# A change to a kernel

A Trainium2 kernel in raw Bass. Each change is traced through the code before it is run; then its result is given, and at the end why.

## The inputs

From the reference program:

~~~python
D_MODEL = 1024
BATCH = 1
SEQ = 512
DEPTH = 2
DEC_BATCH = 8
DEC_SEQ = 8
PAST_LEN = 4096
PAGE_SIZE = 128
HEAD_DIM = 64
H_A = 8
H_B = 8
H_C = D_MODEL // HEAD_DIM
D_A = H_A * HEAD_DIM
D_B = H_B * HEAD_DIM
D_C = H_C * HEAD_DIM
LORA_W = 64
LORA_A = 64
LORA_G = 128
RW_SPLITS = (D_A, 2 * D_A, 3 * D_A, 3 * D_A + LORA_W, 3 * D_A + LORA_W + LORA_A)
RW_COLS = 3 * D_A + LORA_W + LORA_A + LORA_G
FOX_COLS = 3 * D_B + H_B
EVEN_COLS = RW_COLS + FOX_COLS
ODD_COLS = 3 * D_C
D_FF = 4 * D_MODEL
DIL_PAIRS = ((128, 1), (512, 4), (2048, 16))
MAX_WINDOW = max(w for w, _ in DIL_PAIRS)
Q_BLOCK = 128
ROPE_THETA = 10000.0
NORM_EPS = 1e-6
LNX_EPS = 64e-5
ATTN_SCALE = HEAD_DIM ** -0.5
N_EVEN = (DEPTH + 1) // 2
N_ODD = DEPTH // 2
f32 = jnp.float32
kernel_name = "rwkv7_fox_dilated_hybrid_step"
~~~

The reference program's inputs, by name, type and shape:

~~~text
x_prompt: float32 [1, 512, 1024]
x_sample: float32 [8, 8, 1024]
cache_fox_k: float32 [1, 320, 128, 8, 64]
cache_fox_v: float32 [1, 320, 128, 8, 64]
cache_fox_logf: float32 [1, 320, 128, 8]
state_rwkv_wkv: float32 [1, 8, 8, 64, 64]
state_rwkv_shift: float32 [1, 8, 1792]
state_dil_k: float32 [1, 8, 2048, 16, 64]
state_dil_v: float32 [1, 8, 2048, 16, 64]
page_table: int32 [8, 32]
c_prompt: float32 [1, 1024]
c_sample: float32 [8, 1024]
ada_w: float32 [2, 2, 1024, 3072]
ada_b: float32 [2, 2, 3072]
norm_pre: float32 [2, 2, 1024]
norm_post: float32 [2, 2, 1024]
mlp_up: float32 [2, 1024, 4096]
mlp_down: float32 [2, 4096, 1024]
ev_w_in: float32 [1, 1024, 3336]
ev_w_out: float32 [1, 1024, 1024]
rw_mu: float32 [1, 1792]
rw_w0: float32 [1, 512]
rw_w2: float32 [1, 64, 512]
rw_a0: float32 [1, 512]
rw_a2: float32 [1, 64, 512]
rw_g2: float32 [1, 128, 512]
rw_k_k: float32 [1, 512]
rw_k_a: float32 [1, 512]
rw_r_k: float32 [1, 8, 64]
rw_lnx_w: float32 [1, 512]
rw_lnx_b: float32 [1, 512]
fox_b_f: float32 [1, 8]
od_w_in: float32 [1, 1024, 3072]
od_w_out: float32 [1, 1024, 1024]
~~~

## The kernel

This version passes the check below. Parts that the changes do not touch are left out, as marked.

~~~python
from contextlib import ExitStack
import numpy as np
import concourse.bass as bass
from concourse import mybir
P = 128
D = 1024
KC = D // P
NPR = 512
NSEQ, NNEW = 8, 8
NDEC = NSEQ * NNEW
TOK = NPR + NDEC
HALF = TOK // 2
NTILE = NPR // P
HD = 64
DA = 512
RWC, FXC, ODC = 14, 12, 24
RW_COLS = RWC * P
PAGES, PAGE = 32, 128
FF = 4096
DILT = 10
WIN = 2048
SCALE = HD ** -0.5
NEG = -1e30
NW = 4
# ... lines 25 to 29 left out
F16 = mybir.dt.float16
# ... lines 31 to 36 left out
def shape_constants():
# ... lines 38 to 103 left out
    def pack(d):
        at, n = {}, 0
# ... lines 106 to 109 left out
    pair = {}
# ... lines 111 to 120 left out
    def __init__(self, eng, sem, start=0):
        self.eng, self.sem, self.base, self.n = eng, sem, start, 0
# ... lines 123 to 130 left out
def build_trunk(nc, I, O):
    top = ExitStack()
    count = [0]
    live = []
    def sem(name):
        count[0] += 1
        live.append(nc.alloc_semaphore(name=f"{name}_{count[0]}"))
        return live[-1]
# ... lines 139 to 152 left out
    def sb(scope, name, shape, dt=F32):
        count[0] += 1
        return scope.enter_context(nc.sbuf_tensor(f"{name}_{count[0]}", shape, dt))
    bank = [top.enter_context(nc.psum_tensor(f"bank{i}", [P, 512], F32)) for i in range(8)]
# ... lines 157 to 162 left out
    wring = [sb(top, f"wring{i}", [P, KC, P]) for i in range(NW)]
    cst = sb(top, "cst", [P, width(at_c)])
    C = {k: cst[:, o:o + n] for k, (o, n) in at_c.items()}
    mod = sb(top, "mod", [P, 96, 9])
    vec = sb(top, "vec", [P, 106])
    abT = sb(top, "abT", [P, 96])
    omka = sb(top, "omka", [P, 4])
    std = sb(top, "std", [P, TOK])
    rstd = sb(top, "rstd", [P, TOK])
    scT = sb(top, "scT", [P, KC, 32])
    pt_sb = sb(top, "pt_sb", [1, NSEQ * PAGES], I32)
# ... lines 174 to 181 stand in the diff
    passed = sem("passed")
    def wait_apart(eng, s, value):
        eng.wait_ge(s, value)
        eng.sem_inc(passed, 1)
# ... lines 186 to 216 left out
    def load_weights(eng, k, lo, hi):
        view, _, parts = segs[k]
        def one(i, s):
            u = place(k, s)
            wait_apart(eng, w_free, i * BODY + (u + 1))
            dst = wring[u % NW][:, :, :]
            if k in ADA:
                dst = dst.rearrange("p (a b) n -> p a (b n)", a=2)
# ... lines 225 to 234 left out
    def conditioning(subs, modrow):
# ... lines 236 to 241 left out
        def unit(pe, sub, s, out):
            w = wait_weights(pe, ADA[sub], 0, s).rearrange("p (a b) n -> p a (b n)", a=2)
            for g in range(4):
                a, half = g % 2, g // 2
# ... lines 246 to 286 left out
    def load_and_turn(decay):
        with ExitStack() as sc:
# ... lines 289 to 301 left out
            turned, c_turned, v_turned, vec_out, x_out, sig_ok, silu_ok, sct_ok = (
                sem(n) for n in ("turned", "c_turned", "v_turned", "vec_out", "x_out", "sig_ok", "silu_ok", "sct_ok"))
# ... lines 304 to 306 left out
            def as_rows(name, n):
                a = I[name]
                names = "abcd"[:len(a.shape)]
                return a.rearrange(f"{' '.join(names)} -> ({' '.join(names)})").rearrange("(c p) -> c p", p=P)
            pgc = sb(sc, "pgc", [P, 6 * P])
            pg16 = sb(sc, "pg16", [P, 6 * P], F16)
# ... lines 313 to 320 stand in the diff
                    sp.dma_start(crow[0:1, :], I["c_prompt"]).then_inc(c_in, 16)
                    sp.dma_start(crow[1:9, :], I["c_sample"]).then_inc(c_in, 16)
                    sp.dma_start(cst[:, :], I["cst_common"]).then_inc(cst_in, 16)
                    sp.dma_start(xrow[:, 0:4, :], I["x_prompt"][0].rearrange("(t p) n -> p t n", p=P)).then_inc(x_in, 16)
                    sp.dma_start(xrow[0:NDEC, 4, :], I["x_sample"].rearrange("b t n -> (b t) n")).then_inc(x_in, 16)
                    load_weights(sp, ADA[0], 0, NW)
                    sp.dma_start(pgc[:, :], I["cst_pages"]).then_inc(pg_in, 16)
                    stream(sp, ADA[0])
                @block.tensor
                def _(pe):
# ... lines 331 to 358 left out
                    def turn_pages(g, heads):
# ... lines 360 to 367 left out
                        for h in heads:
                            for b in range(4):
                                rows = slice(32 * b, 32 * b + 32)
                                v = lfp[g][rows, :].rearrange("p (j h) -> p h j", h=8)
                                last = nc.tensor.matmul(bank[b][:, h * 64:(h + 1) * 64], v[:, h, :], C["pages"][rows, :], start=True, stop=True,
                                                        tile_position=(32 * b, 0))
# ... lines 374 to 455 left out
                        cond["copy"](dve, nc.vector.tensor_copy, 0, c)
# ... lines 457 to 481 left out
    def dec(ap):
        return ap.rearrange("p (b t) -> p b t", b=NSEQ)
# ... lines 484 to 495 left out
    def inverse(dve, std_ok, done):
        for h in range(2):
            cols = slice(h * HALF, (h + 1) * HALF)
# ... lines 499 to 508 left out
    def renorm(sub, add, whole=False, root_known=False):
        high, rest = split_views(yT)
# ... lines 511 to 582 left out
    def mixed_split():
        high, rest = split_views(hT)
# ... lines 585 to 597 left out
    def project_gated(k, rhs, sub, before=None, sp_last=None):
# ... lines 599 to 631 left out
    def project_split(k, rhs, copy_act, copy_dve, after_pe=None, after_act=None, after_dve=None, on_pool=None, on_sp=None, act_done=None, single=False, before=None,
                      unrolled=False, sp_last=None, between=None, load=None):
        high, rest = rhs
# ... lines 635 to 760 left out
        project_gated(k, split_views(hT), sub, before=mixed_split(), sp_last=sp_last)
    def scaled_copies(dst, scale=1 / WSCALE):
        return (lambda e, oc, ps: nc.scalar.mul(chunk_at(dst, oc, 0, HALF), ps[:, 0:HALF], scale),
                lambda e, oc, ps: nc.vector.tensor_scalar(chunk_at(dst, oc, HALF, TOK), ps[:, 0:HALF], scale, None, ALU.mult))
    def chunk_at(dst, oc, lo, hi):
        if isinstance(dst, tuple):
            first, last, n = dst
            dst, oc = (first, oc) if oc < n else (last, oc - n)
        return dst[:, ds(oc, 1), lo:hi].rearrange("p a n -> p (a n)")
    def mlp(up, down, sub):
        with ExitStack() as sc:
            uT = sb(sc, "uT", [P, FF // P, TOK])
            high, rest = split_views(uT)
# ... lines 774 to 799 left out
    def turn_rows(jobs, extra=None):
        turned, a_out, d_out = sem("row_turned"), sem("row_a"), sem("row_d")
        groups = []
        for src, c0, n, rows in jobs:
# ... lines 804 to 850 left out
    def attend_prompt(npairs, qT, kT, vrows, chunk0, bias_of, scope, S, PT, late_mask=None, out_room=None, on_sp=None, on_pool=None):
# ... lines 852 to 856 left out
        score_ok, add_ok, max_ok, exp_ok, inv_ok, dg_ok, pt_ok, ptc_ok, sum_ok, o_ok, oc_ok = (
            sem(n) for n in ("score_ok", "add_ok", "max_ok", "exp_ok", "inv_ok", "dg_ok", "pt_ok", "ptc_ok", "sum_ok", "o_ok", "oc_ok"))
        scale_ok = sem("scale_ok")
        scored = lambda U, h: bank[2 * (U % 2) + h]
        turned = lambda v: bank[4 + v % 2]
        mixed, total = bank[6], bank[7]
        with nc.Block() as block:
# ... lines 864 to 950 left out
            def _(act):
# ... lines 952 to 960 left out
                def copy_turned(U):
                    pr, qt = divmod(U, 4)
                    for h in range(2):
                        v = 2 * U + h
                        act.wait_ge(pt_ok, v + 1)
                        if qt == 0 and pr >= 2:
                            act.wait_ge(o_ok, pr - 1)
                        nc.scalar.copy(PT[pr % 2][:, h, qt:4 * qt + 1:3, :],
                                       turned(v)[:, 0:P * (qt + 1)].rearrange("p (t q) -> p t q", q=P)).then_inc(ptc_ok, 1)
# ... lines 970 to 978 left out
            def _(pool):
                for U in range(NU):
                    pr, qt = divmod(U, 4)
# ... lines 982 to 984 left out
                    if qt == 0 and pr:
                        pool.wait_ge(sum_ok, pr)
# ... lines 987 to 993 stand in the diff
        N = NSEQ * nu
        NT_ = NSEQ * nt
        NG = nu // SG
        NP = -(-NG // 2)
        lo_of = lambda p: 2 * SG * p
        hi_of = lambda p: min(2 * SG * (p + 1), nu)
        end_of = lambda p: nu + E if p == NP - 1 else hi_of(p)
# ... lines 1001 to 1015 stand in the diff
            psm = sb(sc, "psm", [P, 2, NP, W])
            csum = sb(sc, "csum", [P, 2, W])
# ... lines 1018 to 1030 stand in the diff
            def v_home(t):
                x = t - LAST
                if VR <= x < VR + KR:
# ... lines 1034 to 1040 left out
            def take_v(eng, t):
                x = t - LAST
                if VR <= x < VR + KR:
                    eng.wait_ge(kt_ok, (NT_ - KR + x - VR + 1) * TU)
                elif x >= VR + KR:
                    eng.wait_ge(v_used, used_up_to(t - VR - KR))
                elif t >= VR:
                    eng.wait_ge(v_used, used_up_to(t - VR))
                dst, landed, _ = v_home(t)
                load_v(eng, t, dst, landed)
            with nc.Block() as block:
                @block.sync
                def _(sp):
                    for t in range(KR, NT_):
                        sp.wait_ge(kt_ok, (t - KR + 1) * TU)
# ... lines 1056 to 1070 left out
                def _(pe):
                    def turn(n):
                        t, part = divmod(n, TU)
# ... lines 1074 to 1102 stand in the diff
                        st, o = ST[s % 2], mixed[s % 2]
                        if u0 % (2 * SG) == 0:
                            pe.wait_ge(exp_ok, s * NP + u0 // (2 * SG) + 1)
                        if u0 == 0:
                            if s >= 2:
                                pe.wait_ge(o_out, (s - 1) * E)
                            else:
                                pe.wait_ge(clear, 2)
                        for u in range(u0, u0 + SG):
                            n = s * nu + u
                            t, part = divmod(n, TU)
# ... lines 1114 to 1119 left out
                        last.then_inc(v_used, 1)
                        if u0 + SG == nu:
                            for e in range(E):
                                for j in range(4):
                                    nc.tensor.matmul(o[32 * j:32 * j + 16, 256 * e:256 * e + P], st[:, nu + e, 16 * j:16 * j + 16],
                                                     VNEW[:, 512 * e + j * P:512 * e + (j + 1) * P], start=False, stop=(e == E - 1),
                                                     skip_group_check=E > 1)
                            pe.wait_ge(csum_ok, s + 1)
                            for e in range(E):
# ... lines 1129 to 1132 left out
                            last.then_inc(o_ok, 1)
                    for i in range(slots):
                        if i < N:
                            turn(i)
                        n = i - LAG
                        if 0 <= n < N:
# ... lines 1139 to 1144 stand in the diff
                    pe.wait_ge(o_out, NSEQ * E)
                    for v in range(NSEQ * E):
                        last = nc.tensor.transpose(bank[v // 4][:, (v % 4) * P:(v % 4) * P + P], OD[:, v, :], ident)
# ... lines 1148 to 1167 stand in the diff
                                    exponent(s, p)
                            if r == 2:
                                for p in range(NP // 2, NP):
# ... lines 1171 to 1192 stand in the diff
                    def new_part(s):
                        new = ST[s % 2][:, nu:nu + E, :].rearrange("p e c -> p (e c)")
                        nc.vector.memset(new[NDEC:P, :], NEG).then_inc(clear, 1)
                        dve.wait_ge(new_ok, s + 1)
                        nc.vector.tensor_tensor(new[0:NDEC, :].rearrange("p (h q) -> p h q", q=8), bank[4][0:NDEC, 0:W].rearrange("p (h q) -> p h q", q=8),
                                                new_bias_of(s), ALU.add).then_inc(new_out, 1)
                        dve.wait_ge(pmx_ok, (s + 1) * NP)
                        nc.vector.tensor_reduce(cmx[:, s % 2, :], pmx[:, s % 2, :, :].rearrange("p t c -> p c t"), AX.X, ALU.max).then_inc(cmx_ok, 1)
                        dve.wait_ge(new_out, s + 1)
# ... lines 1202 to 1204 left out
                    def less(s, p):
                        dve.wait_ge(amx_ok, s + 1)
                        v = ST[s % 2][:, lo_of(p):end_of(p), :].rearrange("p (t e) c -> p t (e c)", e=E)
                        nc.vector.tensor_tensor(v, v, amx[:, s % 2, :].unsqueeze(1).to_broadcast([P, (end_of(p) - lo_of(p)) // E, W]),
                                                ALU.subtract).then_inc(sub_ok, 1)
                    def part_sum(s, p):
# ... lines 1211 to 1213 left out
                        nc.vector.tensor_reduce(psm[:, s % 2, p, :].rearrange("p (e c) -> p e c", e=E),
                                                ST[s % 2][:, lo_of(p):end_of(p), :].rearrange("p (t e) c -> p e c t", e=E), AX.X, ALU.add).then_inc(psm_ok, 1)
                        if p == NP - 1:
                            dve.wait_ge(psm_ok, (s + 1) * NP)
                            if s >= 2:
                                dve.wait_ge(o_ok, s - 1)
                            nc.vector.tensor_reduce(csum[:, s % 2, :], psm[:, s % 2, :, :].rearrange("p t c -> p c t"), AX.X, ALU.add).then_inc(csum_ok, 1)
                    def normalise(s):
                        o = mixed[s % 2][:, :].rearrange("p (e c) -> p e c", c=256)
                        dve.wait_ge(o_ok, s + 1)
                        nc.vector.reciprocal(ainv[:, s % 2, :], o[:, 0:E, P]).then_inc(inv_ok, 1)
                        dve.wait_ge(inv_ok, s + 1)
                        for e in range(E):
                            nc.vector.tensor_scalar(OD[:, s * E + e, :], o[:, e, 0:P], ainv[:, s % 2, e:e + 1], None, ALU.mult).then_inc(o_out, 1)
# ... lines 1228 to 1241 stand in the diff
                                    less(s, p)
                            if r == 1:
                                for p in range(NP // 2, NP):
# ... lines 1245 to 1248 left out
                        if n >= 0 and n % nu == nu - 1:
                            normalise(n // nu)
                    dve.wait_ge(back_ok, 1)
                    for vb in range(2 * E):
                        nb = 4 // E
                        for half_ in range(E):
                            for hp in range(2):
                                c, col = chunk0 + 4 * half_, NPR + vb * nb * 8
                                src = bank[vb][64 * hp:64 * hp + 64, :].rearrange("d (b e j r) -> d e j b r", b=nb, e=E, j=4)[:, half_, :, :, 8 * hp:8 * hp + 8]
                                dst = yT[64 * hp:64 * hp + 64, c:c + 4, col:col + nb * 8].rearrange("d j (b q) -> d j b q", b=nb)
# ... lines 1259 to 1286 stand in the diff
            lfrows = sb(outer, "lfrows", [P, 5, 8])
            krows = sb(outer, "krows", [P, 5, 512])
            vT = sb(outer, "vT", [P, 4, TOK])
# ... lines 1290 to 1294 left out
            def load_page(cache):
                src = I[cache][0].rearrange("n p h d -> n p (h d)")
                def load(eng, n, dst, done):
                    for a in range(2):
                        page = eng.value_load(pt_sb[0:1, 2 * n + a:2 * n + a + 1], min_val=0, max_val=319)
                        eng.dma_start(dst[a:P:2, :], src[ds(page, 1), :, :].rearrange("a (p e) n -> (a p) (e n)", e=2)).then_inc(done, 16)
                return load
            load_k, load_v = load_page("cache_fox_k"), load_page("cache_fox_v")
# ... lines 1303 to 1308 left out
            def first_values(pool):
                for t in range(2):
                    load_v(pool, t, V_home[t], v_first[t])
            with ExitStack() as sc:
                qkT = sb(sc, "qkT", [P, 8, TOK])
                vrows = sb(sc, "vrows", [P, 5, 512])
                lf = std[0:8, :]
                t1, t2 = hT[0:8, 0, :], hT[0:8, 1, :]
                ncum = rstd[0:8, 0:NPR]
                minus = flat(hT)[0:8, 2 * TOK:2 * TOK + 8 * P].rearrange("p (h n) -> p h n", h=8)
# ... lines 1319 to 1325 stand in the diff
                        for h in range(2):
                            last = nc.tensor.matmul(bank[4 + h][0:8, 0:HALF], wf[:, k, :], hT[:, k, h * HALF:(h + 1) * HALF],
                                                    start=(k == 0), stop=(k == KC - 1))
                    last.then_inc(f_mm, 1)
                def f_sum(dve, done):
                    dve.wait_ge(f_mm, 1)
                    for h in range(2):
                        nc.vector.tensor_scalar(lf[:, h * HALF:(h + 1) * HALF], bank[4 + h][0:8, 0:HALF], bf_sb[:, 0:1], None, ALU.add).then_inc(z_ok, 1)
# ... lines 1334 to 1344 left out
                def f_scan(dve, done):
                    dve.wait_ge(z_ok, 3)
                    dve.wait_ge(e_ok, 3)
                    nc.vector.tensor_tensor(lf[:, :], t1[:, :], t2[:, :], ALU.subtract).then_inc(f_d, 1)
                    dve.wait_ge(f_d, 1)
                    nc.vector.tensor_tensor_scan(ncum[:, :], C["ones"][0:8, 0:1].to_broadcast([8, NPR]), lf[:, 0:NPR], 0.0, ALU.mult, ALU.add).then_inc(f_d, 1)
# ... lines 1351 to 1383 left out
                def act_extra(act):
                    nc.scalar.copy(split_views(hT)[0], split_views(yT)[0]).then_inc(moved, 1)
                def dve_extra(dve, a_out):
                    nc.vector.tensor_copy(split_views(hT)[1], split_views(yT)[1]).then_inc(moved, 1)
                    dve.wait_ge(a_out, 3)
                    nc.vector.tensor_copy(VNEW[0:NDEC, :], vrows[0:NDEC, 4, :]).then_inc(new_c, 1)
# ... lines 1390 to 1393 left out
                    nc.vector.tensor_tensor(nbias[:, :, :, :].rearrange("p b h q -> p b h q"),
                                            bank[5][0:NDEC, 0:8].unsqueeze(1).unsqueeze(3).to_broadcast([NDEC, NSEQ, 8, 8]),
                                            C["mask_new"][0:NDEC, :].rearrange("p (b q) -> p b q", b=NSEQ).unsqueeze(2).to_broadcast([NDEC, NSEQ, 8, 8]),
                                            ALU.add).then_inc(new_c, 1)
# ... lines 1398 to 1405 left out
                    store_tiles(sp, lfrows, O["fox_logf_p"], O["fox_logf_s"])
                turn_rows([(vT, 0, 4, lambda t: vrows[:, t, :]), (qkT, 4, 4, lambda t: krows[:, t, :])], {"pe": pe_extra, "dve": dve_extra, "act": act_extra, "sp": stores})
# ... lines 1408 to 1417 stand in the diff
            p = sb(sc, "p", [P, RWC, TOK])
# ... lines 1419 to 1424 stand in the diff
            early = sc.enter_context(ExitStack())
            later = sb(sc, "later", [P, 2048])
# ... lines 1427 to 1430 left out
            shT = sb(sc, "shT", [P, RWC, NSEQ])
# ... lines 1432 to 1437 left out
            dif, lerp, lst = sem("dif"), sem("lerp"), flat(bonus)[0:9, 0:RW_COLS]
            ends = sb(early, "ends", [P, RWC, 9])
            shrow = e[:, :, :, :].rearrange("p a b c -> p (a b c)")[0:NSEQ, 2 * TOK:2 * TOK + RW_COLS]
            dd = e[:, :, :, :].rearrange("p a b c -> p (a b) c")
            diff = lambda c: (d[:, c, :] if c < 12 else dd[:, c - 12, :])
            st_dif = Steps(nc.vector, dif)
# ... lines 1444 to 1449 stand in the diff
                    last = nc.tensor.transpose(bank[4][:, 8 * c:8 * c + 8], shrow[:, c * P:(c + 1) * P], ident[0:8, 0:8])
                last.then_inc(sh_t, 1)
# ... lines 1452 to 1457 left out
            def mix(dve, c):
# ... lines 1459 to 1467 left out
                nc.vector.scalar_tensor_tensor(pc, dc, vec[:, V_MU + c:V_MU + c + 1], pc, ALU.mult, ALU.add).then_inc(lerp, 1)
# ... lines 1469 to 1486 left out
            def copy_ends(act):
                for g in range(4):
                    n = 512 if g < 3 else 256
                    act.wait_ge(l_t, g + 1)
                    nc.scalar.copy(lst[:, g * 512:g * 512 + n], bank[4 + g][0:9, 0:n]).then_inc(l_o, 1)
# ... lines 1492 to 1498 left out
            halves = [(c, h, slice(h * HALF, (h + 1) * HALF)) for c in range(4) for h in range(2)]
            with nc.Block() as block:
# ... lines 1501 to 1508 left out
                def _(pe):
                    def lora_job(j):
                        kind, c = jobs[j]
                        pe.wait_ge(lo, j + 1)
                        r = slice(0, 64) if kind == 0 else slice(64, 128) if kind == 1 else slice(0, 128)
                        w = (lora, lora, g2)[kind][r, c * P:(c + 1) * P]
                        src = (tw, p[64:128, 12, :], tg)[kind]
# ... lines 1516 to 1521 stand in the diff
                        lora_job(j)
                        if j in group_behind:
                            cond["group"](pe, 1, group_behind[j])
                        if j == 3:
                            pe.wait_ge(kk2, 1)
                            for i, (c, h, cols) in enumerate(halves):
                                if i >= 2:
                                    pe.wait_ge(n1, i - 1)
                                nc.tensor.matmul(bank[6 + h][:, 0:HALF], C["blockones"], e[:, c, 0, cols], start=True, stop=True).then_inc(s1, 1)
# ... lines 1531 to 1537 left out
                    for i, (c, h, cols) in enumerate(halves):
                        if i >= 4:
                            pe.wait_ge(b_o, i - 3)
                        nc.tensor.matmul(bank[i % 4][:, 0:HALF], C["blockones"], bonus[:, c, cols], start=True, stop=True).then_inc(bs, 1)
# ... lines 1542 to 1545 left out
                def _(act):
                    def lora_out(j):
                        kind, c = jobs[j]
                        act.wait_ge(lm, j + 1)
                        for h in range(2):
                            ps, cols = bank[2 * (j % 2) + h][:, 0:HALF], slice(h * HALF, (h + 1) * HALF)
# ... lines 1552 to 1649 left out
            rr, ro, uu, uo, hh, ho, pm_ok, pm_o, e_ok, e_o, s_ok, s_o, y_ok, y_o, c_ok, o_ok = (
# ... lines 1651 to 1655 left out
            with nc.Block() as block:
# ... lines 1657 to 1660 left out
                def _(pe):
# ... lines 1662 to 1669 left out
                    def matrices(t):
                        for half in range(2):
# ... lines 1672 to 1676 left out
                            for pr in (2 * half, 2 * half + 1):
                                for j, v in enumerate((kdT, bdT)):
                                    for q, hp in ((0, 0), (1, 1), (0, 1), (1, 0)):
                                        if q in chunks(t):
                                            at = 256 * (pr % 2) + 128 * j
# ... lines 1682 to 1963 left out
            with nc.Block() as block:
# ... lines 1965 to 1971 left out
                def _(pe):
# ... lines 1973 to 1992 left out
                    for j in range(4):
                        for b in (2 * j, 2 * j + 1):
                            for a in range(4):
                                at = (b % 2) * 256 + a * 64
# ... lines 1997 to 2093 left out
                def _(dve):
# ... lines 2095 to 2098 left out
                    def spread(pr, m):
                        src = row[0:NDEC, 0, :] if m == 0 else nU
# ... lines 2101 to 2171 left out
                    for c in range(4):
                        nc.vector.tensor_scalar(y[:, c, new], y[:, c, new], vec[:, V_LW + c:V_LW + c + 1], vec[:, V_LB + c:V_LB + c + 1],
                                                ALU.mult, ALU.add).then_inc(scaled, 1)
                    dve.wait_ge(scaled, 9)
                    nc.vector.tensor_tensor(y[:, :, new], y[:, :, new], bonus[:, :, new], ALU.add).then_inc(plus, 1)
# ... lines 2177 to 2179 left out
            late.close()
            recycling(project_mixed)(EVOUT, 0, all_stored)
    def dilated():
# ... lines 2183 to 2189 stand in the diff
            K_home = [flat(vT)[:, i * 1024:(i + 1) * 1024] for i in range(4)]
            k_in = [sem(f"k_in{i}") for i in range(4)]
            oc_in = sem("oc_in")
            def load_tile(name):
                src = I[name][0].rearrange("b w h d -> b w (h d)")
                early = src.rearrange("b (g r) n -> b g r n", r=16)
                def load(eng, n, dst, done):
                    seq, tile = divmod(n, DILT)
# ... lines 2198 to 2201 left out
                    eng.dma_start(dst[:, :], a).then_inc(done, 16)
                return load
            load_k, load_v = load_tile("state_dil_k"), load_tile("state_dil_v")
            def first_reads(sp):
                for t in range(4):
                    load_k(sp, t, K_home[t], k_in[t])
                all_stored(sp)
            def load_consts(sp):
                sp.dma_start(odd_consts[:, :], I["cst_odd"]).then_inc(oc_in, 16)
            with ExitStack() as sc:
# ... lines 2212 to 2218 stand in the diff
                        load_weights(sp, k, s, s + 1)
                    load_weights(sp, ODOUT, 0, NW)
# ... lines 2221 to 2271 left out
                def stores(sp, a_out, d_out):
# ... lines 2273 to 2275 left out
                    store(sp, O["dil_v_s"], VNEW[0:NDEC, :])
# ... lines 2277 to 2280 left out
                turn_rows([(vT, 0, 8, lambda t: vrows[:, t, :] if t < NTILE else VNEW), (qkT, 8, 8, lambda t: krows[:, t, :] if t < NTILE else vrows[:, t, :])],
                          {"pe": lambda pe: cond["turn"](pe, 3), "act": lambda act: None, "dve": lambda dve, a_out: cond["finish"](dve, 3), "sp": stores})
                spare = flat(hT)
# ... lines 2284 to 2291 stand in the diff
        with ExitStack() as sc:
            rows = sb(sc, "orows", [P, 5, D])
            out = O["y_prompt"].rearrange("(t p) n -> p t n", p=P)
            with nc.Block() as block:
                @block.scalar
                def _(act):
                    roots(act, bank[4:6], std1)
                    for c in range(KC):
                        act.wait_ge(turned, c + 1)
                        nc.scalar.copy(rows[:, 0:NTILE, c * P:(c + 1) * P], bank[c % 2][:, :].rearrange("p (t n) -> p t n", t=NTILE)).then_inc(row_a, 1)
                        nc.scalar.copy(rows[0:NDEC, NTILE, c * P:(c + 1) * P], bank[2 + c % 2][0:NDEC, 0:P]).then_inc(smp_a, 1)
# ... lines 2303 to 2318 left out
                def _(sp):
                    for c in range(2, KC + 1, 2):
                        cols = slice((c - 2) * P, c * P)
# ... lines 2322 to 2326 left out
    with top:
        with ExitStack() as even:
            decay = sb(even, "decay", [P, NSEQ, 8, PAGES])
# ... lines 2330 to 2365 left out
~~~

## The check

Each version is built for the chip and then run in the instruction-level simulator with its race detector on. The run must end, and the outputs must be finite and agree with the reference within bounds. A version can fail by a data race, a semaphore race, a deadlock, NaN or inf, wrong values, a read of memory that it has not written, or a refusal by the build. The simulator fills memory that was never written with NaN and refuses most reads of bytes that still belong to an earlier tile.

## Change 1, to the kernel above

~~~diff
--- before.py
+++ after.py
@@ -174,8 +174,6 @@
     pt_col = sb(top, "pt_col", [P, 2], I32)
     bf_sb = sb(top, "bf_sb", [8, 1])
     wf = sb(top, "wf", [P, KC, 8])
-    lora = sb(top, "lora", [P, DA])
-    g2 = sb(top, "g2", [P, DA])
     ident = C["ident"]
     V_MU, V_W0, V_A0, V_KK, V_KA, V_RK, V_LW, V_LB, V_PRE, V_POST = 0, 14, 18, 22, 26, 30, 34, 38, 42, 74
     eps_rms, one_col, eps_lnx, tiny = (C["small"][:, j:j + 1] for j in range(4))
@@ -313,8 +311,7 @@
             small = [(prow[o:o + n, :], as_rows(name, n)) for name, o, n in rows]
             small += [(abrow[:, :], as_rows("ada_b", 96)), (pt_sb[:, :], I["page_table"].rearrange("(o b) p -> o (b p)", o=1)),
                       (bf_sb[:, :], I["fox_b_f"].rearrange("o h -> h o")),
-                      (wf[:, :, :], I["ev_w_in"][0].rearrange("(k p) n -> p k n", p=P)[:, :, RW_COLS + 1536:RW_COLS + 1544]),
-                      (lora[0:64, :], I["rw_w2"][0]), (lora[64:128, :], I["rw_a2"][0]), (g2[:, :], I["rw_g2"][0])]
+                      (wf[:, :, :], I["ev_w_in"][0].rearrange("(k p) n -> p k n", p=P)[:, :, RW_COLS + 1536:RW_COLS + 1544])]
             with nc.Block() as block:
                 @block.sync
                 def _(sp):
@@ -987,7 +984,6 @@
                     for h in range(2):
                         nc.gpsimd.tensor_scalar(DG[h][:, qt, :], ident, rinv[:, U % SR, h:h + 1], None, ALU.mult).then_inc(dg_ok, 1)
     def attend_past(nt, E, TU, KR, VR, LEAD, chunk0, Q, KNEW, VNEW, load_k, load_v, bias_of, new_bias_of, K_home, k_in, V_home=(), v_first=(), LANDED=16):
-        QB, QH, QL = Q
         SG = 4
         nu = nt * TU
         W = 64 * E
@@ -1001,15 +997,17 @@
         NB = 4
         LAG = 2
         VLAG = nu + LEAD
-        turned = [bank[i] for i in (0, 1, 6)]
+        BACK = LAG + 1
+        turned = [bank[0], bank[1]]
         scored = [bank[2], bank[3]]
+        backed = bank[6]
         mixed = [bank[5], bank[7]]
         NT = len(turned)
         with ExitStack() as sc:
             K = K_home
             V = list(V_home) + [sb(sc, f"vslot{i}", [P, 512 * TU]) for i in range(len(V_home), VR)]
-            KH = [sb(sc, f"KH{i}", [P, 512], F16) for i in range(NB)]
-            KL = [sb(sc, f"KL{i}", [P, 512], F16) for i in range(NB)]
+            KT = [sb(sc, f"KT{i}", [P, 512]) for i in range(NB)]
+            SQ = [sb(sc, f"SQ{i}", [P, 256]) for i in range(2)]
             ST = [sb(sc, f"ST{i}", [P, nu + E, 64]) for i in range(2)]
             pmx = sb(sc, "pmx", [P, 2, NP, W])
             cmx, amx = (sb(sc, n, [P, 2, W]) for n in ("cmx", "amx"))
@@ -1018,13 +1016,19 @@
             ainv = sb(sc, "ainv", [P, 2, E])
             OD = sb(sc, "OD", [P, NSEQ * E, P])
             v_in = list(v_first) + [sem(f"v_in{i}") for i in range(len(v_first), VR)]
-            kt_ok, hi_out, lo_out, sc_ok, sc_out, new_ok, new_out, v_used, o_ok, o_out = (
-                sem(n) for n in ("kt_ok", "hi_out", "lo_out", "sc_ok", "sc_out", "new_ok", "new_out", "v_used", "o_ok", "o_out"))
+            kt_ok, kt_a, kt_d, sc_ok, sq_out, bk_ok, sc_out, new_ok, new_out, v_used, o_ok, o_out = (
+                sem(n) for n in ("kt_ok", "kt_a", "kt_d", "sc_ok", "sq_out", "bk_ok", "sc_out", "new_ok", "new_out", "v_used", "o_ok", "o_out"))
             pmx_ok, cmx_ok, amx_ok, sub_ok, exp_ok, psm_ok, csum_ok, inv_ok, clear, back_ok, back_out = (
                 sem(n) for n in ("pmx_ok", "cmx_ok", "amx_ok", "sub_ok", "exp_ok", "psm_ok", "csum_ok", "inv_ok", "clear", "back_ok", "back_out"))
             slots = N + VLAG
             LAST = NT_ - nt
             assert NT_ % KR == 0 and nt >= VR
+            by_dve = lambda n: n % NB == 1
+            def wait_copied(eng, n):
+                if by_dve(n):
+                    eng.wait_ge(kt_d, n // NB + 1)
+                else:
+                    eng.wait_ge(kt_a, n // NB * (NB - 1) + max(n % NB, 1))
             def used_up_to(t):
                 return ((t + 1) * TU + SG - 1) // SG
             late = {x: sem(f"v_late{x}") for x in range(VR + KR, nt) if x % 2 == 1}
@@ -1074,29 +1078,36 @@
                         b = turned[n % NT]
                         pe.wait_ge(k_in[t % KR], LANDED * (t // KR + 1))
                         if n >= NT:
-                            pe.wait_ge(lo_out, n - NT + 1)
+                            wait_copied(pe, n - NT)
                         for j in range(4):
                             last = nc.tensor.transpose(b[:, j * P:(j + 1) * P], K[t % KR][:, 512 * part + j * P:512 * part + (j + 1) * P], ident)
                         last.then_inc(kt_ok, 1)
                     def products(n):
-                        v, i, g = n // nu * E + n % E, n % NB, n // SG
-                        pe.wait_ge(lo_out, n + 1)
+                        i, g, pair, even = n % NB, n // SG, n % SG // 2, n % 2 == 0
+                        wait_copied(pe, n)
                         if n % SG == 0 and g >= 2:
-                            pe.wait_ge(sc_out, g - 1)
+                            pe.wait_ge(sq_out, g - 1)
                         for j in range(4):
-                            o = scored[g % 2][:, (n % SG) * 64 + 16 * j:(n % SG) * 64 + 16 * j + 16]
-                            jc = slice(j * P, (j + 1) * P)
-                            nc.tensor.matmul(o, KH[i][:, jc], QH[:, v, j, :], start=True, stop=False)
-                            nc.tensor.matmul(o, KH[i][:, jc], QL[:, v, j, :], start=False, stop=False)
-                            last = nc.tensor.matmul(o, KL[i][:, jc], QH[:, v, j, :], start=False, stop=True)
+                            last = nc.tensor.matmul(scored[g % 2][32 * j:32 * j + 32, pair * P:(pair + 1) * P], Q[:, n // nu * 2 + n % 2, j, :],
+                                                    KT[i][:, j * P:(j + 1) * P], start=even, stop=not even, tile_position=(0, 32 * j),
+                                                    skip_group_check=True)
                         last.then_inc(sc_ok, 1)
+                    def turn_back(g):
+                        pe.wait_ge(sq_out, g + 1)
+                        if g:
+                            pe.wait_ge(sc_out, 2 * g)
+                        for pair in range(2):
+                            cols = slice(pair * P, (pair + 1) * P)
+                            last = nc.tensor.transpose(backed[:, cols], SQ[g % 2][:, cols], ident)
+                        last.then_inc(bk_ok, 1)
                     def new_scores(s):
                         if s:
                             pe.wait_ge(new_out, s)
                         for e in range(E):
                             for j in range(4):
-                                last = nc.tensor.matmul(bank[4][0:NDEC, 64 * e + 16 * j:64 * e + 16 * j + 16], KNEW[:, j + 4 * e, :],
-                                                        QB[:, s * E + e, j, :], start=True, stop=True)
+                                last = nc.tensor.matmul(bank[4][0:NDEC, 64 * e + 16 * j:64 * e + 16 * j + 16].rearrange("p (h q) -> p h q", h=2),
+                                                        KNEW[:, j + 4 * e, :], Q[:, s * 2 + e, j, :].rearrange("p (h b q) -> p h b q", h=2, b=2)[:, :, e, :],
+                                                        start=True, stop=True)
                         last.then_inc(new_ok, 1)
                     def values(m):
                         s, u0 = divmod(m * SG, nu)
@@ -1139,6 +1150,9 @@
                             products(n)
                             if n % nu == nu - 1:
                                 new_scores(n // nu)
+                        n = i - BACK
+                        if 0 <= n < N and n % SG == SG - 1:
+                            turn_back(n // SG)
                         n = i - VLAG
                         if n >= 0 and n % SG == SG - 1:
                             values(n // SG)
@@ -1148,20 +1162,28 @@
                     last.then_inc(back_ok, 1)
                 @block.scalar
                 def _(act):
-                    def high(n):
+                    def take_turned(n):
                         i = n % NB
                         act.wait_ge(kt_ok, n + 1)
                         if n >= NB:
                             act.wait_ge(sc_ok, n - NB + 1)
-                        nc.scalar.copy(KH[i][:, :], turned[n % NT][:, :]).then_inc(hi_out, 1)
+                        nc.scalar.copy(KT[i][:, :], turned[n % NT][:, :]).then_inc(kt_a, 1)
+                    def take_scores(g):
+                        act.wait_ge(sc_ok, (g + 1) * SG)
+                        if g >= 2:
+                            act.wait_ge(bk_ok, g - 1)
+                        nc.scalar.copy(SQ[g % 2][:, :], scored[g % 2][:, 0:256]).then_inc(sq_out, 1)
                     def exponent(s, p):
                         st = ST[s % 2]
                         act.wait_ge(sub_ok, s * NP + p + 1)
                         nc.scalar.activation(st[:, lo_of(p):end_of(p), :], st[:, lo_of(p):end_of(p), :], ACT.Exp).then_inc(exp_ok, 1)
                     for i in range(slots):
-                        if i < N:
-                            high(i)
-                        s, r = divmod(i - LAG - nu, nu)
+                        if i < N and not by_dve(i):
+                            take_turned(i)
+                        n = i - LAG
+                        if 0 <= n < N and n % SG == SG - 1:
+                            take_scores(n // SG)
+                        s, r = divmod(i - BACK - nu, nu)
                         if 0 <= s < NSEQ:
                             if r == 1:
                                 for p in range(NP // 2):
@@ -1171,22 +1193,25 @@
                                     exponent(s, p)
                 @block.vector
                 def _(dve):
-                    def low(n):
+                    def take_turned(n):
                         i = n % NB
-                        dve.wait_ge(hi_out, n + 1)
-                        nc.vector.tensor_tensor(KL[i][:, :], turned[n % NT][:, :], KH[i][:, :], ALU.subtract).then_inc(lo_out, 1)
+                        dve.wait_ge(kt_ok, n + 1)
+                        if n >= NB:
+                            dve.wait_ge(sc_ok, n - NB + 1)
+                        nc.vector.tensor_copy(KT[i][:, :], turned[n % NT][:, :]).then_inc(kt_d, 1)
                     def half(g):
                         s, gs = divmod(g, NG)
                         if gs == 0 and s >= 2:
                             dve.wait_ge(o_ok, s - 1)
-                        dve.wait_ge(sc_ok, (g + 1) * SG)
+                        dve.wait_ge(bk_ok, g + 1)
                         u0 = gs * SG
-                        view = lambda x: x.rearrange("p (t h q) -> p t h q", t=SG // E, q=8)
-                        nc.vector.tensor_tensor(view(ST[s % 2][:, u0:u0 + SG, :].rearrange("p t c -> p (t c)")), view(scored[g % 2][:, 0:64 * SG]),
-                                                bias_of(s, u0 // E, SG // E), ALU.add).then_inc(sc_out, 1)
+                        for b in range(2):
+                            nc.vector.tensor_tensor(ST[s % 2][:, u0 + b:u0 + SG:2, :].rearrange("p a (h q) -> p a h q", q=8),
+                                                    backed[:, 0:256].rearrange("p (a h b q) -> p a h b q", a=2, b=2, q=8)[:, :, :, b, :],
+                                                    bias_of(s, u0, b), ALU.add).then_inc(sc_out, 1)
                         if gs % 2 == 1 or gs == NG - 1:
                             p = gs // 2
-                            dve.wait_ge(sc_out, g + 1)
+                            dve.wait_ge(sc_out, 2 * g + 2)
                             nc.vector.tensor_reduce(pmx[:, s % 2, p, :].rearrange("p (e c) -> p e c", e=E),
                                                     ST[s % 2][:, lo_of(p):hi_of(p), :].rearrange("p (t e) c -> p e c t", e=E),
                                                     AX.X, ALU.max).then_inc(pmx_ok, 1)
@@ -1228,14 +1253,14 @@
                     for o in mixed:
                         nc.vector.memset(o[:, :], 1.0).then_inc(clear, 1)
                     for i in range(slots + 1):
-                        if i < N:
-                            low(i)
-                        n = i - LAG
+                        if i < N and by_dve(i):
+                            take_turned(i)
+                        n = i - BACK
                         if 0 <= n < N and n % SG == SG - 1:
                             half(n // SG)
                             if n % nu == nu - 1:
                                 new_part(n // nu)
-                        s, r = divmod(i - LAG - nu, nu)
+                        s, r = divmod(i - BACK - nu, nu)
                         if 0 <= s < NSEQ:
                             if r == 0:
                                 for p in range(NP // 2):
@@ -1259,28 +1284,22 @@
                                 nc.vector.tensor_copy(dst, src).then_inc(back_out, 1)
                     dve.wait_ge(back_out, 4 * E * E)
     def query_steps(Q, src, halves):
-        dst, high, rest = Q
-        zero, qb_ok = sem("zero"), sem("qb_ok")
+        zero, q_ok = sem("zero"), sem("q_ok")
         def on_dve(dve):
-            n = 0
-            nc.vector.memset(dst[:, :, :, :], 0.0).then_inc(zero, 1)
+            nc.vector.memset(Q[:, :, :, :], 0.0).then_inc(zero, 1)
             dve.wait_ge(zero, 1)
-            for half in range(halves):
+            for b in range(2):
                 for j in range(4):
                     for hp in range(2):
                         r = slice(64 * hp, 64 * hp + 64)
-                        n += 1
-                        nc.vector.tensor_scalar(dst[r, half::halves, j, 8 * hp:8 * hp + 8], dec(src[r, 4 * half + j, NPR:TOK]), SCALE, None,
-                                                ALU.mult).then_inc(qb_ok, 1)
-            dve.wait_ge(qb_ok, n)
-            nc.vector.tensor_copy(high[:, :, :, :], dst[:, :, :, :]).then_inc(qb_ok, 1)
-            dve.wait_ge(qb_ok, n + 1)
-            nc.vector.tensor_tensor(rest[:, :, :, :], dst[:, :, :, :], high[:, :, :, :], ALU.subtract).then_inc(qb_ok, 1)
-            dve.wait_ge(qb_ok, n + 2)
+                        at = 16 * hp + 8 * b
+                        nc.vector.tensor_scalar(Q[r, b::2, j, at:at + 8], dec(src[r, (4 * b if halves == 2 else 0) + j, NPR:TOK]), SCALE, None,
+                                                ALU.mult).then_inc(q_ok, 1)
+            dve.wait_ge(q_ok, 16)
         return on_dve
     def fox(decay):
         with ExitStack() as outer:
-            QB, QH, QL = [sb(outer, n, [P, NSEQ, 4, 16], dt) for n, dt in (("QB", F32), ("QH", F16), ("QL", F16))]
+            Q = sb(outer, "Q", [P, 2 * NSEQ, 4, 32])
             KNEW = sb(outer, "KNEW", [P, 4, NDEC])
             VNEW = sb(outer, "VNEW", [P, 512])
             nbias = sb(outer, "nbias", [NDEC, NSEQ, 8, 8])
@@ -1319,7 +1338,7 @@
                 NB = sb(sc, "NB", [P, 8, NPR])
                 f_mm, z_ok, e_ok, f_d, nb_mm, nb_out, knew = (sem(n) for n in ("f_mm", "z_ok", "e_ok", "f_d", "nb_mm", "nb_out", "knew"))
                 first = renorm(0, False, whole=True, root_known=True)
-                steps = query_steps((QB, QH, QL), qkT, 1)
+                steps = query_steps(Q, qkT, 1)
                 def f_pe(pe, act_out, dve_out):
                     first["whole"](pe)
                     for k in range(KC):
@@ -1408,10 +1427,9 @@
                 attend_prompt(4, qkT[:, 0:4, :], qkT[:, 4:8, :], vrows, 4, lambda h, n: NB[:, h, 0:n], sc,
                               [sb(sc, f"S{i}", [P, 2, NPR]) for i in range(3)], [sb(sc, f"PT{i}", [P, 2, 13, P]) for i in range(2)], C["causal"],
                               on_sp=first_reads, on_pool=first_values)
-            def bias_of(vs, t0, n):
-                v = decay[:, vs, :, t0:t0 + n].rearrange("p h t -> p t h")
-                return v.unsqueeze(3).to_broadcast([P, n, 8, 8])
-            attend_past(PAGES // 2, 1, 2, 4, 8, 2, 4, (QB, QH, QL), KNEW, VNEW, load_k, load_v, bias_of,
+            def bias_of(vs, u0, b):
+                return decay[:, vs, :, u0 + b:u0 + 4:2].rearrange("p h a -> p a h").unsqueeze(3).to_broadcast([P, 2, 8, 8])
+            attend_past(PAGES // 2, 1, 2, 4, 8, 3, 4, Q, KNEW, VNEW, load_k, load_v, bias_of,
                         lambda s: nbias[:, s, :, :], K_home, k_in, V_home, v_first, LANDED=32)
     def rwkv():
         with ExitStack() as sc:
@@ -1419,6 +1437,9 @@
             d = sb(sc, "d", [P, 12, TOK])
             e = sb(sc, "e", [P, 4, 2, TOK])
             bonus = sb(sc, "bonus", [P, 4, TOK])
+            lora = sb(sc, "lora", [P, DA])
+            g2 = sb(sc, "g2", [P, DA])
+            lora_in = sem("lora_in")
             rc = sb(sc, "rc", [P, width(at_rw)])
             R = {k: rc[:, o:o + n] for k, (o, n) in at_rw.items()}
             S = [sb(sc, f"S{i}", [P, 4, 64]) for i in range(2)]
@@ -1444,6 +1465,9 @@
             def read_shift(sp):
                 sp.dma_start(shrow, I["state_rwkv_shift"][0]).then_inc(sh_in, 16)
                 sp.dma_start(rc[:, :], I["cst_rwkv"]).then_inc(rc_in, 16)
+                sp.dma_start(lora[0:64, :], I["rw_w2"][0]).then_inc(lora_in, 16)
+                sp.dma_start(lora[64:128, :], I["rw_a2"][0]).then_inc(lora_in, 16)
+                sp.dma_start(g2[:, :], I["rw_g2"][0]).then_inc(lora_in, 16)
             def turn_shift(pe, act_out, dve_out):
                 pe.wait_ge(sh_in, 16)
                 for c in range(RWC):
@@ -1516,6 +1540,7 @@
                         for h in range(2):
                             last = nc.tensor.matmul(bank[2 * (j % 2) + h][:, 0:HALF], w, src[:, h * HALF:(h + 1) * HALF], start=True, stop=True)
                         last.then_inc(lm, 1)
+                    pe.wait_ge(lora_in, 48)
                     pe.wait_ge(th, 2)
                     group_behind = {1: 0, 5: 1, 7: 2, 9: 3, 11: 4}
                     for j in range(12):
@@ -2183,7 +2208,7 @@
         with ExitStack() as outer:
             odd_consts = sb(outer, "odd_consts", [P, width(at_od)])
             R = {k: odd_consts[:, o:o + n] for k, (o, n) in at_od.items()}
-            QB, QH, QL = [sb(outer, n, [P, 2 * NSEQ, 4, 16], dt) for n, dt in (("QBd", F32), ("QHd", F16), ("QLd", F16))]
+            Q = sb(outer, "Qd", [P, 2 * NSEQ, 4, 32])
             KNEW = sb(outer, "KNEWd", [P, 8, NDEC])
             VNEW = sb(outer, "VNEWd", [P, D])
             vT = sb(outer, "vTd", [P, 8, TOK])
@@ -2212,7 +2237,7 @@
                 qkT = sb(sc, "qkTd", [P, 16, TOK])
                 cond = conditioning([3], [flat(hT)[:, 2 * TOK:2 * TOK + 12 * P]])
                 sw_ok, sin_ok, cos_ok, rot, nw = (sem(n) for n in ("sw_ok", "sin_ok", "cos_ok", "rot", "new_rows"))
-                steps = query_steps((QB, QH, QL), qkT, 2)
+                steps = query_steps(Q, qkT, 2)
                 def load_both(sp):
                     rest = sorted([(place(ODIN, s), ODIN, s) for s in range(NW, ODC)] + [(place(ADA[3], s), ADA[3], s) for s in range(24)])
                     for _, k, s in rest:
@@ -2284,8 +2309,8 @@
                 S = [spare[:, 3584:4608].rearrange("p (h n) -> p h n", h=2)] + [sb(sc, f"Sd{i}", [P, 2, NPR]) for i in range(2)]
                 PT = [spare[:, 0:26 * P].rearrange("p (h t q) -> p h t q", h=2, t=13), sb(sc, "PTd", [P, 2, 13, P])]
                 attend_prompt(8, qkT[:, 0:8, :], qkT[:, 8:16, :], vrows, 0, lambda h, n: R["lc_prompt"][:, NPR - n:NPR], sc, S, PT, out_room=all_stored, on_sp=first_reads)
-            attend_past(DILT, 2, 2, 4, 8, 0, 0, (QB, QH, QL), KNEW, VNEW, load_k, load_v,
-                        lambda s, t0, n: R["lc_past"].rearrange("p (t q) -> p t q", t=DILT)[:, t0:t0 + n, :].unsqueeze(2).to_broadcast([P, n, 16, 8]),
+            attend_past(DILT, 2, 2, 4, 8, 1, 0, Q, KNEW, VNEW, load_k, load_v,
+                        lambda s, u0, b: R["lc_past"].rearrange("p (t q) -> p t q", t=DILT)[:, u0 // 2:u0 // 2 + 2, :].unsqueeze(2).to_broadcast([P, 2, 8, 8]),
                         lambda s: R["lc_new"][0:NDEC, 8 * s:8 * s + 8].unsqueeze(1).to_broadcast([NDEC, 16, 8]), K_home, k_in)
     def add_and_store():
         std1, inv1, scaled, added, turned, row_a, smp_a = (sem(n) for n in ("std1", "inv1", "scaled", "added", "turned", "row_a", "smp_a"))
~~~

### Trace

1. Hunks in order.
 - `lora` and `g2` leave the top scope, and their three loads leave `small`.
 - `attend_past` drops the `QB, QH, QL` unpack. `turned` shrinks to banks 0 and 1, and `backed` = bank 6. `BACK = 3`.
 - `KT` (4 x [P,512] f32) replaces `KH`/`KL`, and `SQ` (2 x [P,256]) is new. Semaphores `kt_a`, `kt_d`, `sq_out`, `bk_ok` replace `hi_out`, `lo_out`. Helpers `by_dve` and `wait_copied` are added.
 - PE: `turn`, `products`, `turn_back` and `new_scores` change.
 - ACT: `take_turned`, `take_scores` and the exponent slot change. DVE: `take_turned`, `half` and the slots change.
 - `query_steps` fills one `Q` of [P,16,4,32]. Fox and dilated pass `Q`, new `bias_of`, and LEAD 3 and 1.
 - rwkv allocates `lora`, `g2`, `lora_in`, loads them in `read_shift`, and PE waits for 48.

2. Does the removal from `small` leave a stale count? The loop over `small` and its wait are left out, so whether the value is a length or a constant cannot be read. For the new home, three DMAs of 16 each give 48, and `pe.wait_ge(lora_in, 48)` stands before the first `lora_job`. Only the full total passes. Partitions 0:64 and 64:128 of `lora` and all of `g2` are written, so every slice `r` has a writer. The rest of the reading code is unchanged.

3. Is `Q` laid out as its readers assume? For b=0, j=0, hp=1, `at` = 16. `Q[64:128, 0::2, 0, 16:24]` is [64,8,8], as is `dec(src[...])`. Column = 16hp + 8b + q. Slot 2s+b holds only its own b columns; the rest stays zero from the memset, ordered by `zero`. There are 2*4*2 = 16 increments, matching `q_ok, 16`. Fox (halves 1) puts chunk j in both parities; dilated puts chunk 4b+j. Both agree with the unit order: in fox every unit has all 8 heads, in dilated n%2 = e because nu = 20 is even.

4. `products`, first trips. n=0: `start` True, rows 32j..32j+31, columns 0:128 of bank 2, slot 0. n=1: `start` False, same columns, slot 1. The Trainium skill's PSUM page says a first_mm clears bits over the bank in the written quadrants, and data stays. n=0 set the bits, so n=1 adds; the zero columns of each slot keep the parities apart. n=2 starts pair 1 and clears quadrant j, but pair 0 is already complete. n=3 adds to pair 1. Four j's lie in four quadrants with K=128, so these are column tiles, not different row tiles. Each start partition 0/32/64/96 matches `(0, 32 * j)`. All 128 rows of columns 0:256 are written before `take_scores` copies them.

5. Does the turn back restore order? `SQ` row 32j+16hp+8b+q becomes column pair*128 + that. The view `(a h b q)` with b=2, q=8 gives h = 2j+hp. Output `ST[..., u0+b:u0+4:2, :]` holds units u0+b+2a, each with 64 columns in (h q). Fox bias `decay[..., u0+b:u0+4:2]` picks the same units, shape [P,2,8,8]. Dilated rows `u0//2 + a` are tile (u0+2a+b)//2. Three free dims on each operand is the old shape class too (the old bias had t, h, broadcast). Only one input is PSUM, and the write is f32 to SBUF.

6. `new_scores`: for E=1 e=0, slot 2s, b=0 columns, [128,2,8], into 16 output columns viewed 2x8. For E=2 e=1, slot 2s+1, b=1. Both land at 64e+16j+8h+q, which `new_part` reads.

7. Copy counts. ACT takes n = 0,2,3,4,6,7; DVE takes 1,5. `wait_copied` for 0 wants kt_a 1, for 2 wants 2, for 3 wants 3, for 4 wants 3+1=4, for 5 wants kt_d 2. All match issue order; each semaphore has one incrementing engine. `turn(3)` writes bank 1 after kt_d 1; `turn(4)` writes bank 0 after kt_a 2. `KT[i]` is overwritten only after `sc_ok` n-3, which is products(n-4). Middle trip n=65: i=1, wants sc_ok 62, products(61). No gap.

8. Scored, SQ and backed.
 - products of g=2 wait sq_out 1, so bank 2 was copied by take_scores(0).
 - take_scores(2) waits bk_ok 1, so `SQ[0]` was read by turn_back(0).
 - turn_back(1) waits sc_out 2, so both adds of half(0) are through bank 6. half(1) waits bk_ok 2.
 - The max waits 2g+2, the two increments per group.
 No two engines meet on banks 2, 3 or 6.

9. Can the slot order deadlock? PE slot i runs turn(i), products(i-2), turn_back of n=i-3, values. turn_back needs take_scores from ACT slot i-1, which needs products(i-3) from PE slot i-1. half on DVE slot i needs turn_back in PE slot i, placed before values. Dilated is tight: values(s,0) runs at PE slot (s+1)20+4 and exponent(s,0) at ACT slot +4. That ACT slot first needs turn(i) and products(i-2), both earlier than values in the PE slot. Its `sub_ok` comes from DVE slot +3, whose half condition is false (n%4 = 0). Fox has values at +6, exponent at +4. Both close.

10. Reuse of `ST`: half with gs=0 at DVE slot 32s+6 wants o_ok s-1, raised at PE slot 32s-1+3 = 32s+2. Earlier, so no cycle. The final turn_back is at i = N+2, the final exponent at N+5, inside `slots` = N+35 for fox and N+21 for dilated. The pool and V-load bodies are partly left out; `take_v` waits on v_used only, and the values end and the new_part slot both moved by one.

11. End phase: banks 0 to 3 are reused after `o_out` NSEQ*E. The last normalise follows values, exp, sub and all score copies, so earlier readers are ordered.

12. Space. Fox attend_past changes by -4096 (lora, g2) +4096 (Q) +2048 (SQ) = +2048 bytes; KT equals KH+KL at 8192. It then needs about 62 KiB: six V slots 24, ST 16.5, KT 8, SQ 2, OD 4, sums about 6. The prompt scope, closed before it, held qkT 18, vrows 10, NB 16, S 12, PT 26, above 80 KiB. So the peak does not rise there. Dilated falls by 2048; rwkv is level.

13. Weighing: counts, layouts, banks and slot order all agree. What stays unseen is the `small` wait and the semaphore total (about three more). The riskiest new access is the DVE read of bank 6 between two `turn_back`s, closed by `pe.wait_ge(sc_out, 2 * g)` and `dve.wait_ge(bk_ok, g + 1)`. The forecast is a pass.

Verdict before the run: it passes the check (chance of passing: 83 in 100).

### Result

The version passed the check. It also gave the right result on a Trainium2 chip.

## Why change 1 passed

A near version failed with a data race:

~~~text
PsumBankConflict: PSUM bank conflict (core 0): Activation READ(bank2) and the earlier PE WRITE(bank2) both use PSUM bank 2, partitions 0-31, and nothing orders them: the earlier instruction is PE instruction #1145 and engine Activation is only synchronized with PE instructions through #1140.
Prior Instruction I-9901 :  PE Matmult wait:S[kt_a_177]>=4 out=[dt.float32@bank2_set+256:[[512, 32], [1, 128]]] in=[dt.float32@KT0_155_set:[[512, 128], [1, 128]], dt.float32@Q_73_set:[[2048, 128], [1, 32]]] start_tensor_calc=True stop_tensor_calc=False tile_size=(128, 32) tile_position=(0, 0) 
[cut]
~~~

From that version to this one (the hunks that bear on the fault; 2 others are left out):

~~~diff
--- before.py
+++ after.py
@@ -999,7 +999,7 @@
         VLAG = nu + LEAD
         BACK = LAG + 1
-        turned = [bank[i] for i in (0, 1, 6)]
-        scored = [bank[2][:, 256 * i:256 * i + 256] for i in range(2)]
-        backed = [bank[3][:, 256 * i:256 * i + 256] for i in range(2)]
+        turned = [bank[0], bank[1]]
+        scored = [bank[2], bank[3]]
+        backed = bank[6]
         mixed = [bank[5], bank[7]]
         NT = len(turned)
@@ -1095,9 +1095,9 @@
                     def turn_back(g):
                         pe.wait_ge(sq_out, g + 1)
-                        if g >= 2:
-                            pe.wait_ge(sc_out, 2 * g - 2)
+                        if g:
+                            pe.wait_ge(sc_out, 2 * g)
                         for pair in range(2):
                             cols = slice(pair * P, (pair + 1) * P)
-                            last = nc.tensor.transpose(backed[g % 2][:, cols], SQ[g % 2][:, cols], ident)
+                            last = nc.tensor.transpose(backed[:, cols], SQ[g % 2][:, cols], ident)
                         last.then_inc(bk_ok, 1)
                     def new_scores(s):
@@ -1173,5 +1173,5 @@
                         if g >= 2:
                             act.wait_ge(bk_ok, g - 1)
-                        nc.scalar.copy(SQ[g % 2][:, :], scored[g % 2]).then_inc(sq_out, 1)
+                        nc.scalar.copy(SQ[g % 2][:, :], scored[g % 2][:, 0:256]).then_inc(sq_out, 1)
                     def exponent(s, p):
                         st = ST[s % 2]
@@ -1208,5 +1208,5 @@
                         for b in range(2):
                             nc.vector.tensor_tensor(ST[s % 2][:, u0 + b:u0 + SG:2, :].rearrange("p a (h q) -> p a h q", q=8),
-                                                    backed[g % 2].rearrange("p (a h b q) -> p a h b q", a=2, b=2, q=8)[:, :, :, b, :],
+                                                    backed[:, 0:256].rearrange("p (a h b q) -> p a h b q", a=2, b=2, q=8)[:, :, :, b, :],
                                                     bias_of(s, u0, b), ALU.add).then_inc(sc_out, 1)
                         if gs % 2 == 1 or gs == NG - 1:
~~~

The easiest place to break is a PSUM bank that PE fills for one group while another engine drains the previous group. The rule comes from the PSUM skill page: two engines may not touch one bank in the same 32-partition quadrant at once, even in different columns. The message applies the same rule.

Here `scored = [bank[2], bank[3]]` gives consecutive groups separate banks. Bank 2 is next rewritten by group 2, after `pe.wait_ge(sq_out, g - 1)` shows `take_scores(0)` done; that copy itself waits `sc_ok` 4, so all of group 0's writes precede it.

The near version put both groups in bank 2, at columns 0 and 256, under the same wait two groups back. The message names the pair: the Matmult waiting `kt_a` >= 4, writing bank 2 +256, is `products(4)`, j = 0, since 4 // 4 * 3 + 1 = 4. The Activation read is likely `take_scores(0)`, which waits only for `products(3)`.

The halves of bank 3 had the same shape: `turn_back(g)` against the DVE adds of `half(g - 1)`, with only `2 * g - 2` awaited. That is likely a second race; its message was not run. Now `backed` is bank 6, and `pe.wait_ge(sc_out, 2 * g)` orders every reuse.

The trace in hindsight. Step 8 decided it: it follows banks 2, 3 and 6 through `sq_out`, `bk_ok` and `sc_out`, and the counts recompute.

Step 9, "That ACT slot first needs turn(i) and products(i-2)", is false: at dilated slot 24, 22 % 4 = 2, so `take_scores` does not run, and `take_turned(24)` waits `sc_ok` 21, which is `products(20)`. The order still closes. Step 10, "`take_v` waits on v_used only", is false: for `VR <= x < VR + KR` it waits `kt_ok`, which PE still raises once per `turn`, so that count did not change. Step 12, "about 62 KiB", is false: its own parts, 24 + 16.5 + 8 + 2 + 4 + 6, make 60.5, still below the 82 of the prompt scope.

Step 2 left the `small` total open and step 10 the Pool lines; the pass settles both for the simulator, and the chip also gave the right result. Six V slots in step 12 assumes two in `V_home`, whose definition is left out.

To carry over. When a change makes PE, ScalarE and VectorE hand groups along through PSUM, check each reuse by bank and quadrant, not by column range: a wait two groups back suffices for two banks, not for two halves of one.
